# A change to a kernel

A Trainium2 kernel in Tile for eight cores. Each change is traced through the code before it is run; then its result is given, and at the end why.

## The inputs

From the reference program:

~~~python
D_MODEL = 1024
BATCH = 1
SEQ = 1024
DEPTH = 2
HEAD_DIM = 64
A_HEADS = 4
A_WIDTH = A_HEADS * HEAD_DIM
DILATED_PATTERNS = ((128, 1), (512, 4), (2048, 16))
ALIBI_MAX_EXP = 8.0
B_HEADS = 6
B_Q_RANK = 256
B_KV_RANK = 128
B_NOPE = 64
B_ROPE = 32
B_V = 64
B_QK = B_NOPE + B_ROPE
B_WIDTH = B_HEADS * B_V
C_HEADS = 6
C_KV_HEADS = 2
C_WIDTH = C_HEADS * HEAD_DIM
C_KV_WIDTH = C_KV_HEADS * HEAD_DIM
MIX_WIDTH = A_WIDTH + B_WIDTH + C_WIDTH
GRID_W = 64
ROPE_THETA = 10000.0
Q_BLOCK = 128
NORM_EPS = 1e-6
MASK_VALUE = -1e30
IN_SPLITS = (A_WIDTH, A_WIDTH, A_WIDTH, A_WIDTH,
             B_Q_RANK, B_KV_RANK, B_ROPE, B_WIDTH,
             C_WIDTH, C_KV_WIDTH, C_KV_WIDTH, C_WIDTH)
IN_COLS = sum(IN_SPLITS)
kernel_name = 'hybrid_dilated_mla_axial_gqa_encoder'
_drawn_inputs = setup_float32
def setup_float32(seed: int = 0) -> dict:
    key = jax.random.key(0)
    ks = jax.random.split(key, 16)
    def nrm(k, shape, scale):
        return jax.random.normal(k, shape, jnp.float32) * scale
    def gain(k, shape):
        return 1.0 + 0.02 * jax.random.normal(k, shape, jnp.float32)
    return {
        'x': jax.random.normal(ks[0], (BATCH, SEQ, D_MODEL), jnp.float32),
        'norm_g': gain(ks[1], (DEPTH, D_MODEL)),
        'w_in': nrm(ks[2], (DEPTH, D_MODEL, IN_COLS), D_MODEL ** -0.5),
        'a_q_norm_g': gain(ks[3], (DEPTH, HEAD_DIM)),
        'a_k_norm_g': gain(ks[4], (DEPTH, HEAD_DIM)),
        'b_q_lat_norm_g': gain(ks[5], (DEPTH, B_Q_RANK)),
        'b_kv_lat_norm_g': gain(ks[6], (DEPTH, B_KV_RANK)),
        'w_b_q_up': nrm(ks[7], (DEPTH, B_Q_RANK, B_HEADS * B_QK), B_Q_RANK ** -0.5),
        'w_b_kv_up': nrm(ks[8], (DEPTH, B_KV_RANK, B_HEADS * (B_NOPE + B_V)), B_KV_RANK ** -0.5),
        'b_q_norm_g': gain(ks[9], (DEPTH, B_QK)),
        'b_k_norm_g': gain(ks[10], (DEPTH, B_QK)),
        'c_q_norm_g': gain(ks[11], (DEPTH, HEAD_DIM)),
        'c_k_norm_g': gain(ks[12], (DEPTH, HEAD_DIM)),
        'w_out': nrm(ks[13], (DEPTH, MIX_WIDTH, D_MODEL), MIX_WIDTH ** -0.5),
    }
def setup_float32(seed=0):
    import zlib
    import numpy as np
    out = dict(_drawn_inputs(seed))
    spreads = {}
    factors = {'norm_g': 8.0,
     'a_q_norm_g': 8.0,
     'a_k_norm_g': 8.0,
     'b_q_lat_norm_g': 8.0,
     'b_kv_lat_norm_g': 8.0,
     'b_q_norm_g': 8.0,
     'b_k_norm_g': 8.0,
     'c_q_norm_g': 8.0,
     'c_k_norm_g': 8.0}
    for name, (base, spread) in spreads.items():
        noise = np.random.default_rng([zlib.crc32(name.encode()), seed]).standard_normal(out[name].shape)
        drawn = base * np.exp(spread * noise) if base else spread * noise
        out[name] = jnp.asarray(drawn.astype(out[name].dtype))
    for name, factor in factors.items():
        out[name] = (out[name] * factor).astype(out[name].dtype)
    return out
def setup_inputs():
    return {k: jnp.asarray(v).astype(jnp.bfloat16) for k, v in setup_float32(0).items()}
~~~

## The kernel

This version passes the check below.

~~~python
import numpy as np
import concourse.bass as bass
import concourse.tile as tile
from concourse import mybir
F32 = mybir.dt.float32
F16 = mybir.dt.float16
BF16 = mybir.dt.bfloat16
ACT = mybir.ActivationFunctionType
ALU = mybir.AluOpType
AX = mybir.AxisListType
GROUPS = [list(range(8))]
EPS = 1e-6
NEG = -30000.0
def input_shard_spec():
    return {"x": (None, ("core_a", "core_b", "hbm"), None)}
def _tables():
    p = np.arange(128)[:, None, None]
    t = np.arange(15)[None, :, None]
    q = np.arange(128)[None, None, :]
    def f(d):
        d = np.abs(d)
        cnt = (d <= 64) * 1.0 + ((d % 4 == 0) & (d <= 256)) + (d % 16 == 0)
        with np.errstate(divide="ignore"):
            m = np.where(cnt > 0, np.log(np.maximum(cnt, 1)), NEG)
        return m, -d.astype(np.float64)
    m2, dd2 = f(128 * (t - 7) + q - p)
    slopes = 2.0 ** (-8.0 * np.arange(1, 5) / 4)
    bt = np.stack([m2 + s * dd2 for s in slopes], axis=1).astype(np.float32)
    ids = np.eye(128).astype(np.float16)
    tt = np.arange(1024)
    fr = 10000.0 ** (-2.0 * np.arange(16) / 32)
    def cs(pos):
        a = (pos.astype(np.float32)[:, None] * fr.astype(np.float32)[None, :]).astype(np.float64)
        c, s = np.cos(a), np.sin(a)
        return np.concatenate([c, c], 1), np.concatenate([-s, s], 1)
    cb, sb = cs(tt)
    cr, sr = cs(tt // 64)
    cc, sc = cs(tt % 64)
    rope = np.concatenate([cb, sb, cr, cc, sr, sc], 1).astype(np.float32)
    return bt, ids, rope
def kernel(tc, ins, outs):
    nc = tc.nc
    out = outs[0]
    bt_np, ids_np, rope_np = _tables()
    bt_d = nc.inline_tensor(bt_np, name="tab_bt")
    ids_d = nc.inline_tensor(ids_np, name="tab_ids")
    rope_d = nc.inline_tensor(rope_np, name="tab_rope")
    from contextlib import ExitStack
    with ExitStack() as es:
        cp = es.enter_context(tc.sbuf_pool(name="const", bufs=1))
        wp = es.enter_context(tc.sbuf_pool(name="wts", bufs=1))
        kp = es.enter_context(tc.sbuf_pool(name="kv", bufs=1))
        sp = es.enter_context(tc.sbuf_pool(name="work", bufs=2))
        pp = es.enter_context(tc.psum_pool(name="ps", bufs=1))
        def tmp(*shape):
            n = int(np.prod(shape))
            t = sp.tile([128, 576], F32, name="tmp", tag="tmp", bufs=4)
            v = t[:, 0:n]
            if len(shape) == 2:
                v = v.rearrange("p (a b) -> p a b", a=shape[0])
            return v
        def bank(tag, bufs, dt):
            return pp.tile([128, 512] if dt == F32 else [128, 1024], dt, name="ps" + tag, tag=tag, bufs=bufs)
        def psS(dt=F32):
            return bank("S", 3, dt)
        def psT(dt=F32):
            return bank("T", 2, dt)
        turn = [0]
        def psX(dt=F16):
            return bank("X", 1, dt)
        def psO(dt=F32):
            return bank("O", 2, dt)
        def psP():
            turn[0] += 1
            return psX() if turn[0] % 3 == 0 else psO(F16)
        wz = cp.tile([128, 512], BF16, name="wz", tag="xx2")
        nc.vector.memset(wz[:], 0.0)
        junk = wz
        wu = psO()
        for _ in range(13):
            nc.tensor.matmul(wu[:], lhsT=wz[:, 0:128], rhs=wz[:], start=True, stop=True)
        dstA = kp.tile([128, 8 * (512 + 260)], F16, name="dstA")
        dstA2 = kp.tile([128, 8 * 512], F16, name="dstA2")
        dstC = kp.tile([128, 8 * (256 + 130)], F16, name="dstC")
        dstC2 = kp.tile([128, 8 * 256], F16, name="dstC2")
        dstBh = kp.tile([128, 8 * 1024], F16, name="dstBh")
        dstBl = kp.tile([128, 8 * 768], F16, name="dstBl")
        dstBv = kp.tile([128, 8 * 390], F16, name="dstBv")
        nc.vector.memset(dstA2[64:128], 0.0)
        nc.scalar.copy(out=dstC2[64:128].rearrange("p (a b) -> p a b", a=4), in_=wz[64:128].unsqueeze(1).to_broadcast([64, 4, 512]))
        def after(later, earlier):
            tc.add_manual_dep(later.ins, earlier if isinstance(earlier, str) else earlier.ins.name,
                              mybir.DependencyInfo(mybir.DependencyClass.Sync, mybir.DependencyReason.DATA), reason="order")
        def collective(n, outs_):
            return tc.collective(replica_groups=GROUPS, shared_outs=outs_, sems=n)
        dsts = [t[:] for t in (dstC, dstC2, dstA, dstA2, dstBh, dstBl, dstBv)]
        entry0 = ExitStack()
        cc0 = entry0.enter_context(collective(3, dsts))
        ready0 = list(cc0.barrier_signals)[0].name
        nc.scalar.preload_act_table_set("natural_log_exp_and_others")
        xbf = cp.tile([128, 1024], BF16, name="xbf", tag="xx")
        nc.sync.dma_start(out=xbf[:], in_=ins["x"][0])
        ng = {}
        def load_ng(l, eng):
            ng[l] = cp.tile([128, 1024], BF16, name=f"ng{l}", tag="ng")
            eng.dma_start(out=ng[l][:], in_=ins["norm_g"][l:l + 1, :].to_broadcast([128, 1024]))
        load_ng(0, nc.scalar)
        ids = cp.tile([128, 128], F16, name="ids")
        nc.scalar.dma_start(out=ids[:], in_=ids_d[:])
        ident = ids[:]
        identb = cp.tile([128, 128], BF16, name="identb")
        gains = {}
        def load_gain(n, w, eng):
            t = cp.tile([128, 2, w], BF16, name="g_" + n)
            d = eng.dma_start(out=t[:], in_=ins[n][:, :].unsqueeze(0).to_broadcast([128, 2, w]))
            if n in ("a_q_norm_g", "b_q_lat_norm_g"):
                seq(d, ready0)
            gains[n] = t
        RNG = {"KC": (2208, 2464), "B": (1024, 1440), "KA": (256, 768), "QC": (1824, 2208), "QA": (0, 256),
               "GC": (2464, 2848), "GA": (768, 1024), "GB": (1440, 1824)}
        GOFF = {"GC": 0, "GA": 384, "GB": 640}
        gtile = {}
        def load_w(l, names, dep=None):
            r = {}
            win = ins["w_in"][l].rearrange("(k p) c -> p k c", p=128)
            def dma(o, i):
                d = nc.sync.dma_start(out=o, in_=i)
                if dep is not None:
                    after(d, dep)
            for n in names:
                if n == "kvup":
                    t = wp.tile([128, 768], BF16, name="w_kvup")
                    dma(t[:], ins["w_b_kv_up"][l])
                elif n == "qup":
                    t = wp.tile([128, 2, 576], BF16, name="w_qup")
                    dma(t[:], ins["w_b_q_up"][l].rearrange("(k p) c -> p k c", p=128))
                elif n == "out":
                    t = wp.tile([128, 8, 1024], BF16, name="w_o", tag="G16")
                    dma(t[:], ins["w_out"][l].rearrange("(k p) c -> p k c", p=128))
                elif n in GOFF:
                    a, b = RNG[n]
                    if l not in gtile:
                        gtile[l] = wp.tile([128, 8, 1024], BF16, name="w_G", tag="G16")[:]
                    t = gtile[l][:, :, GOFF[n]:GOFF[n] + b - a]
                    dma(t, win[:, :, a:b])
                else:
                    a, b = RNG[n]
                    t = wp.tile([128, 8, b - a], BF16, name="w_" + n)
                    dma(t[:], win[:, :, a:b])
                if n == "B":
                    r["QB"], r["KB"] = t[:, :, 0:256], t[:, :, 256:416]
                r[n] = t
            return r
        def seq(later, earlier):
            tc.add_manual_dep(later.ins, earlier if isinstance(earlier, str) else earlier.ins.name,
                              mybir.DependencyInfo(mybir.DependencyClass.NoSync, mybir.DependencyReason.DATA), reason="order")
        W0 = load_w(0, ["KC"])
        pid = nc.sync.partition_id()
        rope = cp.tile([128, 192], F32, name="rope")
        nc.sync.dma_start(out=rope[:], in_=rope_d[bass.ds(pid * 128, 128), :])
        W0.update(load_w(0, ["QC", "B"]))
        for n, w in (("c_k_norm_g", 64), ("c_q_norm_g", 64), ("b_kv_lat_norm_g", 128), ("b_k_norm_g", 96), ("b_q_norm_g", 96),
                     ("a_k_norm_g", 64), ("a_q_norm_g", 64), ("b_q_lat_norm_g", 256)):
            load_gain(n, w, nc.scalar if n[0] == "c" else nc.gpsimd)
        bt = cp.tile([128, 4, 8, 128], F32, name="bt")
        def bc(ap, shape):
            return ap.to_broadcast(shape)
        tabs = {}
        def make_tabs(l, dep=None, order=None, parts="CBA"):
            def gtt(**kw):
                i = nc.gpsimd.tensor_tensor(**kw)
                if dep is not None:
                    after(i, dep)
                if order is not None:
                    seq(i, order)
            for qk in "kq" if "C" in parts else "":
                cg = cp.tile([128, 64], F32, name=f"cgC{qk}{l}", tag=f"cgC{qk}")
                sg = cp.tile([128, 64], F32, name=f"sgC{qk}{l}", tag=f"sgC{qk}")
                g = gains[f"c_{qk}_norm_g"][:, l, :]
                gtt(out=cg[:], in0=rope[:, 64:128], in1=g, op=ALU.mult)
                gv = g.rearrange("p (a b c) -> p a b c", a=2, b=2)
                sv = sg[:].rearrange("p (a b c) -> p a b c", a=2, b=2)
                rv = rope[:, 128:192].rearrange("p (a b c) -> p a b c", a=2, b=2)
                for b in range(2):
                    gtt(out=sv[:, :, b, :], in0=rv[:, :, b, :], in1=gv[:, :, 1 - b, :], op=ALU.mult)
                tabs["C", qk, l] = (cg, sg)
            for qk in "kq" if "B" in parts else "":
                cgb = cp.tile([128, 96], F32, name=f"cgB{qk}{l}", tag=f"cgB{qk}")
                sgb = cp.tile([128, 32], F32, name=f"sgB{qk}{l}", tag=f"sgB{qk}")
                g = gains[f"b_{qk}_norm_g"][:, l, :]
                if qk == "q":
                    gtt(out=cgb[:, 0:64], in0=gains["b_k_norm_g"][:, l, 0:64], in1=g[:, 0:64], op=ALU.mult)
                gtt(out=cgb[:, 64:96], in0=rope[:, 0:32], in1=g[:, 64:96], op=ALU.mult)
                for b in range(2):
                    gtt(out=sgb[:, 16 * b:16 * b + 16], in0=rope[:, 32 + 16 * b:48 + 16 * b],
                        in1=g[:, 80 - 16 * b:96 - 16 * b], op=ALU.mult)
                tabs["B", qk, l] = (cgb, sgb)
            if "A" in parts:
                ga = cp.tile([128, 64], F32, name=f"gA{l}", tag="gA")
                gtt(out=ga[:], in0=gains["a_k_norm_g"][:, l, :], in1=gains["a_q_norm_g"][:, l, :], op=ALU.mult)
                tabs["A", "q", l] = ga
        QT = {n: cp.tile([128, h, 128], F16, name="T" + n) for n, h in
              (("1C", 6), ("2C", 6), ("1A", 4), ("2A", 4), ("1B", 6), ("2B", 6), ("3B", 6))}
        nc.gpsimd.memset(QT["2C"][64:128], 0.0)
        nc.gpsimd.memset(QT["2A"][64:128], 0.0)
        zA = cp.tile([128, 64 + 16], F16, name="zA")
        zB = cp.tile([128, 96 + 16], F16, name="zB")
        nc.vector.memset(zA[:], 0.0)
        nc.vector.memset(zB[:], 0.0)
        epst = {}
        for m in (1, 64, 96):
            epst[m] = cp.tile([128, 1], F32, name=f"eps{m}")
            nc.vector.memset(epst[m][:], m * EPS)
        def rstd(ss, n, eps):
            r = sp.tile([128, n], F32, name=f"rstd{n}", bufs=4)
            nc.scalar.activation(out=r[:], in_=ss, func=ACT.Ln, bias=eps)
            nc.scalar.activation(out=r[:], in_=r[:], func=ACT.Exp, scale=-0.5)
            return r
        def const_col(shape, cols, val, name):
            t = cp.tile(shape, F16, name=name)
            nc.vector.memset(cols(t), val)
            return t
        last = lambda t: t[:, :, t.shape[2] - 1:]
        srcV = {k: const_col([128, n * 193], lambda t: t[:, n * 128:].rearrange("p (h d) -> p h d", h=n)[:, :, 64:65], 1.0, "src1" + k)
                for k, n in (("C", 2), ("A", 4))}
        VBt = const_col([128, 6, 65], last, 1.0, "VB")
        tokL = {("C", True): const_col([128, 2, 65], last, 1.0, "kLC"), ("A", True): const_col([128, 4, 65], last, 1.0, "kLA"),
                ("B", True): const_col([128, 6, 97], last, 1.0, "kLB"), ("C", False): const_col([128, 6, 65], last, 0.0, "qLC"),
                ("A", False): const_col([128, 4, 65], last, 0.0, "qLA"), ("B", False): const_col([128, 6, 97], last, 0.0, "qLB")}
        def send(cc, n, dst):
            tot = 0
            for d, m in dst:
                tot += cc.remote_dma_broadcast_einops(d, m, remote_sem=cc.sems[n], repeat="R p f -> S p R f")
            cc.wait_inc(cc.sems[n], tot, acquire=[d for d, _ in dst])
            return cc.last_trigger
        def flat(t):
            return t.rearrange("p a b -> p (a b)")
        def sumsq(x, ss):
            nc.scalar.activation(out=tmp(512), in_=x[:, 0:512], func=ACT.Square, accum_out=ss[:, 0:1])
            nc.vector.tensor_tensor_reduce(out=tmp(512), in0=x[:, 512:1024], in1=x[:, 512:1024], scale=1.0, scalar=0.0,
                                           op0=ALU.mult, op1=ALU.add, accum_out=ss[:, 1:2])
        def layer(l, x_in, ssx, W, cc, emit_x, hooks):
            hl = l == 0
            ms = sp.tile([128, 1], F32, name="ms")
            nc.vector.tensor_scalar(out=ms[:], in0=ssx[:, 0:1], scalar1=ssx[:, 1:2], scalar2=1.0 / 1024, op0=ALU.add, op1=ALU.mult)
            rx = rstd(ms[:], 1, epst[1][:])
            hi = sp.tile([128, 1024], F16, name="hhi", tag="hy", bufs=1)
            gx = ng[l]
            hT = sp.tile([128, 8, 128], F16, name="hT", bufs=1)
            if hl:
                lo = sp.tile([128, 1024], F16, name="hlo", tag="P", bufs=3)
                lT = sp.tile([128, 8, 128], F16, name="lT", tag="lTy", bufs=1)
            for j in range(2):
                c = slice(512 * j, 512 * j + 512)
                if hl:
                    hf = tmp(512)
                    nc.vector.scalar_tensor_tensor(out=hf, in0=x_in[:, c], scalar=rx[:], in1=gx[:, c], op0=ALU.mult, op1=ALU.mult)
                    nc.scalar.copy(out=hi[:, c], in_=hf)
                    nc.vector.tensor_sub(lo[:, c], hf, hi[:, c])
                else:
                    nc.vector.scalar_tensor_tensor(out=hi[:, c], in0=x_in[:, c], scalar=rx[:], in1=gx[:, c], op0=ALU.mult, op1=ALU.mult)
                for src, dst in ((hi, hT), (lo, lT)) if hl else ((hi, hT),):
                    ps = psP()
                    for k in range(4):
                        nc.tensor.transpose(ps[:, 128 * k:128 * k + 128], src[:, 512 * j + 128 * k:512 * j + 128 * k + 128], ident)
                    d = flat(dst[:, 4 * j:4 * j + 4, :])
                    if src is hi:
                        first_hT = nc.scalar.copy(out=d, in_=ps[:, 0:512])
                    else:
                        nc.vector.tensor_copy(out=d, in_=ps[:, 0:512])
            hooks[4](first_hT)
            def proj(ps, w, n, lon, pin=None):
                for k in range(8):
                    i = nc.tensor.matmul(ps[:, 0:n], lhsT=hT[:, k, :], rhs=w[:, k, 0:n], start=k == 0, stop=k == 7 and not (hl and lon))
                    if pin is not None and k == 0:
                        seq(i, pin)
                if hl and lon:
                    for k in range(8):
                        i = nc.tensor.matmul(ps[:, 0:lon], lhsT=lT[:, k, :], rhs=w[:, k, 0:lon], start=False, stop=k == 7)
                R.setdefault("pe", []).append(i)
            def head_rms(p3s, nh, d, dim, scaled, eps, pin=None):
                sq = tmp(nh, d)
                h0 = 0
                for p3 in p3s:
                    n = p3.shape[1]
                    a = nc.scalar.activation(out=sq[:, h0:h0 + n, :], in_=p3, func=ACT.Square, scale=1.0 if scaled else dim ** -0.5)
                    if pin is not None:
                        seq(a, pin)
                    h0 += n
                ss = sp.tile([128, nh], F32, name=f"ss{nh}", bufs=4)
                nc.vector.tensor_reduce(out=ss[:], in_=sq, axis=AX.X, op=ALU.add)
                return rstd(ss[:], nh, eps)
            def rbc(r, h0, nh, d):
                return r[:, h0:h0 + nh].unsqueeze(2).to_broadcast([128, nh, d])
            def hbc(t, nh):
                return t.unsqueeze(1).to_broadcast([128, nh, t.shape[1]])
            def swap_halves(eng, o, x, sg, nh, blocks):
                for b in range(2):
                    if blocks == 1:
                        o0, i0 = 16 * b, 16 * (1 - b)
                        eng.tensor_tensor(out=o[:, :, o0:o0 + 16], in0=x[:, :, i0:i0 + 16], in1=hbc(sg[:, o0:o0 + 16], nh), op=ALU.mult)
                    else:
                        ov = o.rearrange("p h (a b c) -> p h a b c", a=2, b=2)[:, :, :, b, :]
                        xv = x.rearrange("p h (a b c) -> p h a b c", a=2, b=2)[:, :, :, 1 - b, :]
                        gv = sg[:].rearrange("p (a b c) -> p a b c", a=2, b=2)[:, :, b, :]
                        eng.tensor_tensor(out=ov, in0=xv, in1=gv.unsqueeze(1).to_broadcast([128, nh, 2, 16]), op=ALU.mult)
            def split_key(kr, nh, L, H):
                nc.scalar.copy(out=H[:], in_=kr.unsqueeze(2).to_broadcast([128, nh, 2, 64]))
                nc.vector.tensor_sub(L[:, :, 0:64], kr, H[:, :, 0, :])
            def transposes(ps, src3, nh, rows):
                for h in range(nh):
                    i = nc.tensor.transpose(ps[0:rows, 128 * h:128 * h + 128], src3[:, h], ident)
                R.setdefault("pe", []).append(i)
            R = {}
            order = "CAB"
            def keys64(kind, nk, wname, vcol, dst, dst2):
                n = 128 * nk
                ps = psS()
                proj(ps, W[wname], n, 64 * nk, R["pe"][-1] if kind == "A" else None)
                yield
                s1 = srcV[kind]
                V = s1[:, nk * 128:].rearrange("p (h d) -> p h d", h=nk)
                k3 = ps[:, 0:64 * nk].rearrange("p (h d) -> p h d", h=nk)
                r = head_rms([k3], nk, 64, 64, False, epst[1][:], R.get("QCh") if kind == "A" else None)
                nc.scalar.copy(out=V[:, :, 0:64], in_=ps[:, vcol:vcol + 64 * nk].rearrange("p (h d) -> p h d", h=nk))
                L = tokL[kind, True]
                H = sp.tile([128, nk, 2, 64], F16, name=f"{kind}H", tag=f"tokH{nk}", bufs=1) if hl else None
                if kind == "C" or hl:
                    kr = tmp(nk, 64)
                    nc.vector.tensor_tensor(out=kr, in0=k3, in1=rbc(r, 0, nk, 64), op=ALU.mult)
                    if kind == "C":
                        t2 = tmp(nk, 64)
                        cg, sg = tabs["C", "k", l]
                        swap_halves(nc.vector, t2, kr, sg, nk, 2)
                        nc.vector.tensor_tensor(out=kr, in0=kr, in1=hbc(cg[:], nk), op=ALU.mult)
                        nc.vector.tensor_add(kr if hl else L[:, :, 0:64], kr, t2)
                    if hl:
                        split_key(kr, nk, L, H)
                else:
                    nc.vector.tensor_tensor(out=L[:, :, 0:64], in0=k3, in1=rbc(r, 0, nk, 64), op=ALU.mult)
                yield
                s2 = sp.tile([65, nk * 128], F16, name=f"src2{kind}", bufs=1)
                pl = psP()
                transposes(pl, L, nk, 65)
                d2 = dst2[:, 0:8 * nk * 128].rearrange("p (r f) -> p r f", r=8)
                if hl:
                    transposes(pl[:, 512:], H[:].rearrange("p h a b -> p h (a b)"), nk, 128)
                    nc.scalar.copy(out=s1[:, 0:nk * 128], in_=pl[:, 512:512 + nk * 128])
                    nc.vector.tensor_copy(out=s2[:], in_=pl[0:65, 0:nk * 128])
                    d1 = dst[:, 0:8 * nk * 193].rearrange("p (r f) -> p r f", r=8)
                    R["t" + kind] = send(cc, order.index(kind), [(d1, s1[:]), (d2[0:65], s2[:])])
                    R["k" + kind] = d1, d2, d1[:, :, nk * 128:]
                else:
                    nc.vector.tensor_copy(out=s2[:], in_=pl[0:65, 0:nk * 128])
                    d1 = dst[:, 0:8 * nk * 65].rearrange("p (r f) -> p r f", r=8)
                    R["t" + kind] = send(cc, order.index(kind), [(d1, s1[:, nk * 128:]), (d2[0:65], s2[:])])
                    R["k" + kind] = None, d2, d1
                yield
            def latent(psl, rl, g, n):
                nk = n // 128
                hi_ = sp.tile([128, n], F16, name="lath", tag=f"lath{n}", bufs=1)
                if not hl:
                    nc.vector.scalar_tensor_tensor(out=hi_[:], in0=psl, scalar=rl[:], in1=g, op0=ALU.mult, op1=ALU.mult)
                    return [hi_]
                lf = tmp(n)
                lo_ = sp.tile([128, n], F16, name="latl", tag=f"latl{n}", bufs=1)
                nc.vector.scalar_tensor_tensor(out=lf, in0=psl, scalar=rl[:], in1=g, op0=ALU.mult, op1=ALU.mult)
                nc.scalar.copy(out=hi_[:], in_=lf)
                nc.vector.tensor_sub(lo_[:], lf, hi_[:])
                return [hi_, lo_]
            def latent_T(parts, n, bank_=psP):
                nk = n // 128
                px = bank_()
                for i, s in enumerate(parts):
                    for k in range(nk):
                        c = (i * nk + k) * 128
                        nc.tensor.transpose(px[:, c:c + 128], s[:, 128 * k:128 * k + 128], ident)
                T = sp.tile([128, len(parts) * nk, 128], F16, name="latT", tag=f"latT{n}", bufs=1)
                nc.vector.tensor_copy(out=flat(T[:]), in_=px[:, 0:len(parts) * nk * 128])
                return [[T[:, i * nk + k, :] for k in range(nk)] for i in range(len(parts))]
            def split96(k, L):
                H = sp.tile([128, 6, 96], F16, name="tokBH", bufs=1)
                nc.scalar.copy(out=H[:], in_=k)
                nc.gpsimd.tensor_sub(L[:, :, 0:96], k, H[:])
                return H
            def keysB():
                ps = psS()
                proj(ps, W["KB"], 160, 160)
                yield
                sse = sp.tile([128, 2], F32, name="sse")
                nc.scalar.activation(out=junk[:, 0:128], in_=ps[:, 0:128], func=ACT.Square, scale=128 ** -0.5, accum_out=sse[:, 0:1])
                nc.scalar.activation(out=junk[:, 128:160], in_=ps[:, 128:160], func=ACT.Square, scale=96 ** -0.5, accum_out=sse[:, 1:2])
                r = rstd(sse[:, 0:1], 1, epst[1][:])
                parts = latent(ps[:, 0:128], r, gains["b_kv_lat_norm_g"][:, l, :], 128)
                pe = sp.tile([128, 1, 32], F32, name="pe", bufs=1)
                nc.scalar.copy(out=pe[:, 0, :], in_=ps[:, 128:160])
                epe = sp.tile([128, 1], F32, name="epe")
                nc.gpsimd.tensor_scalar(out=epe[:], in0=sse[:, 1:2], scalar1=EPS, scalar2=None, op0=ALU.add)
                cg, sg = tabs["B", "k", l]
                per = sp.tile([128, 1, 32], F32, name="per", bufs=1)
                swap_halves(nc.gpsimd, per, pe, sg, 1, 1)
                nc.gpsimd.tensor_tensor(out=pe[:, 0, :], in0=pe[:, 0, :], in1=cg[:, 64:96], op=ALU.mult)
                nc.gpsimd.tensor_tensor(out=per[:, 0, :], in0=pe[:, 0, :], in1=per[:, 0, :], op=ALU.add)
                yield
                latT = latent_T(parts, 128)
                pus = []
                for hh in range(2):
                    pu = psS()
                    for i in range(len(latT)):
                        nc.tensor.matmul(pu[:, 0:384], lhsT=latT[i][0], rhs=W["kvup"][:, 384 * hh:384 * hh + 384],
                                         start=i == 0, stop=i == len(latT) - 1)
                    pus.append(pu[:, 0:384].rearrange("p (h d) -> p h d", h=3))
                yield
                sq = tmp(6, 64)
                for hh in range(2):
                    nc.scalar.activation(out=sq[:, 3 * hh:3 * hh + 3, :], in_=pus[hh][:, :, 0:64], func=ACT.Square, scale=96 ** -0.5)
                ss = sp.tile([128, 6], F32, name="ss6", bufs=4)
                nc.vector.tensor_reduce(out=ss[:], in_=sq, axis=AX.X, op=ALU.add)
                for hh in range(2):
                    nc.scalar.copy(out=VBt[:, 3 * hh:3 * hh + 3, 0:64], in_=pus[hh][:, :, 64:128])
                r = rstd(ss[:], 6, epe[:])
                L = tokL["B", True]
                kb = sp.tile([128, 6, 96], F32, name="kb", tag="tmpq", bufs=1)[:] if hl else L
                for hh in range(2):
                    h3 = slice(3 * hh, 3 * hh + 3)
                    nc.vector.tensor_tensor(out=kb[:, h3, 0:64], in0=pus[hh][:, :, 0:64], in1=rbc(r, 3 * hh, 3, 64), op=ALU.mult)
                nc.gpsimd.tensor_tensor(out=kb[:, :, 64:96], in0=per[:].to_broadcast([128, 6, 32]), in1=rbc(r, 0, 6, 32), op=ALU.mult)
                yield
                if hl:
                    H = split96(kb, L)
                yield
                sl = sp.tile([97, 768], F16, name="srcBl", bufs=1)
                dl = dstBl[0:97].rearrange("p (r f) -> p r f", r=8)
                dv = dstBv[:].rearrange("p (r f) -> p r f", r=8)
                dh = None
                if hl:
                    sh = sp.tile([96, 768], F16, name="srcBh", bufs=1)
                    px = psX()
                    transposes(px, H, 6, 96)
                    nc.scalar.copy(out=sh[:], in_=px[0:96, 0:768])
                    dh = dstBh[0:96, 0:6144].rearrange("p (r f) -> p r f", r=8)
                yield
                px = psX()
                transposes(px, L, 6, 97)
                nc.vector.tensor_copy(out=sl[:], in_=px[0:97, 0:768])
                R["tB"] = send(cc, 2, ([(dh, sh[:])] if hl else []) + [(dl, sl[:]), (dv, flat(VBt[:]))])
                R["kB"] = dh, dl, dv
                hooks[2](R["tB"])
                yield
            def queries64(kind, nh, wname):
                ps = psS()
                proj(ps, W[wname], 64 * nh, 64 * nh)
                q3 = ps[:, 0:64 * nh].rearrange("p (h d) -> p h d", h=nh)
                if kind == "A":
                    qr = sp.tile([128, nh, 64], F32, name="qrA", bufs=1)[:]
                    nc.scalar.copy(out=qr, in_=q3)
                    q3 = qr
                yield
                if kind == "C":
                    qr = tmp(nh, 64)
                r = head_rms([q3], nh, 64, 64, True, epst[64][:])
                if kind == "A":
                    yield
                L = tokL[kind, False]
                fin = qr if hl else L[:, :, 0:64]
                nc.vector.tensor_tensor(out=qr, in0=q3, in1=rbc(r, 0, nh, 64), op=ALU.mult)
                if kind == "C":
                    t2 = tmp(nh, 64)
                    cg, sg = tabs["C", "q", l]
                    swap_halves(nc.vector, t2, qr, sg, nh, 2)
                    nc.vector.tensor_tensor(out=qr, in0=qr, in1=hbc(cg[:], nh), op=ALU.mult)
                    nc.vector.tensor_add(fin, qr, t2)
                else:
                    nc.vector.tensor_tensor(out=fin, in0=qr, in1=hbc(tabs["A", "q", l][:], nh), op=ALU.mult)
                    yield
                if hl:
                    H = sp.tile([128, nh, 2, 64], F16, name=f"{kind}H", tag=f"tokH{nh}", bufs=1)
                    R["Q%sh" % kind] = nc.scalar.copy(out=H[:, :, 0, :], in_=qr)
                    (nc.vector if kind == "C" else nc.gpsimd).tensor_sub(H[:, :, 1, :], qr, H[:, :, 0, :])
                yield
                T1, T2 = QT["1" + kind], QT["2" + kind]
                px = psP() if kind == "C" else psX()
                if hl:
                    transposes(px, H[:].rearrange("p h a b -> p h (a b)"), nh, 128)
                    nc.scalar.copy(out=flat(T1[:]), in_=px[:, 0:nh * 128])
                    nc.gpsimd.tensor_copy(out=flat(T2[0:64]), in_=flat(T1[0:64]))
                else:
                    transposes(px, L, nh, 65)
                    nc.scalar.copy(out=flat(T2[0:65]), in_=px[0:65, 0:nh * 128])
                R["q" + kind] = T1, T2
                yield
            def queriesB():
                ps = psS()
                proj(ps, W["QB"], 256, 256)
                lq = flat(sp.tile([128, 6, 96], F32, name="lq", tag="tmpq", bufs=1)[:])[:, 0:256]
                nc.scalar.copy(out=lq, in_=ps[:, 0:256])
                yield
                ss = sp.tile([128, 1], F32, name="ssq")
                nc.scalar.activation(out=junk[:, 0:256], in_=lq, func=ACT.Square, scale=1.0 / 16, accum_out=ss[:])
                r = rstd(ss[:], 1, epst[1][:])
                yield
                parts = latent(lq, r, gains["b_q_lat_norm_g"][:, l, :], 256)
                yield
                qT = latent_T(parts, 256, psX)
                yield
                q = sp.tile([128, 6, 96], F32, name="qb", tag="tmpq", bufs=1)[:]
                for j in range(2):
                    pu = psS()
                    ops = [(qT[i][k], k) for i in range(len(qT)) for k in range(2)]
                    for n, (a, k) in enumerate(ops):
                        nc.tensor.matmul(pu[:, 0:288], lhsT=a, rhs=W["qup"][:, k, 288 * j:288 * j + 288], start=n == 0, stop=n == len(ops) - 1)
                    nc.scalar.copy(out=q[:, 3 * j:3 * j + 3, :], in_=pu[:, 0:288].rearrange("p (h d) -> p h d", h=3))
                yield
                sq = tmp(6, 96)
                nc.scalar.activation(out=sq, in_=q, func=ACT.Square)
                ss = sp.tile([128, 6], F32, name="ss6", bufs=4)
                nc.vector.tensor_reduce(out=ss[:], in_=sq, axis=AX.X, op=ALU.add)
                yield
                r = rstd(ss[:], 6, epst[96][:])
                nc.vector.tensor_tensor(out=q, in0=q, in1=rbc(r, 0, 6, 96), op=ALU.mult)
                cg, sg = tabs["B", "q", l]
                t2 = tmp(6, 32)
                L = tokL["B", False]
                fin = q if hl else L
                swap_halves(nc.gpsimd, t2, q[:, :, 64:96], sg, 6, 1)
                nc.gpsimd.tensor_tensor(out=q[:, :, 64:96], in0=q[:, :, 64:96], in1=hbc(cg[:, 64:96], 6), op=ALU.mult)
                yield
                nc.vector.tensor_tensor(out=fin[:, :, 0:64], in0=q[:, :, 0:64], in1=hbc(cg[:, 0:64], 6), op=ALU.mult)
                nc.vector.tensor_add(fin[:, :, 64:96], q[:, :, 64:96], t2)
                yield
                if hl:
                    H = split96(q, L)
                yield
                T1, T2, T3 = QT["1B"], QT["2B"], QT["3B"]
                px = psX()
                if hl:
                    transposes(px, H, 6, 96)
                    nc.scalar.copy(out=flat(T1[0:96]), in_=px[0:96, 0:768])
                    nc.gpsimd.tensor_copy(out=flat(T2[0:96]), in_=flat(T1[0:96]))
                    yield
                    px = psX()
                    transposes(px, L[:, :, 0:96], 6, 96)
                    nc.scalar.copy(out=flat(T3[0:96]), in_=px[0:96, 0:768])
                else:
                    transposes(px, L, 6, 97)
                    nc.scalar.copy(out=flat(T2[0:97]), in_=px[0:97, 0:768])
                    yield
                R["qB"] = T1[0:96], T2[0:97], T3[0:96]
                yield
            def gate(kind, wname, n):
                ps = psS()
                proj(ps, W[wname], n, 0)
                z = sp.tile([128, 384], F32, name="gz", bufs=1)[:, 0:n]
                nc.vector.tensor_scalar(out=z, in0=ps[:, 0:n], scalar1=-40.0, scalar2=None, op0=ALU.max)
                yield
                e = tmp(n)
                nc.scalar.activation(out=e, in_=z, func=ACT.Exp, scale=-1.0)
                nc.scalar.activation(out=e, in_=e, func=ACT.Ln, bias=1.0)
                nc.scalar.activation(out=e, in_=e, func=ACT.Exp, scale=-1.0)
                sg = sp.tile([128, n], F16, name=f"sg{kind}", bufs=1)
                nc.gpsimd.tensor_tensor(out=sg[:], in0=e, in1=z, op=ALU.mult)
                R["g" + kind] = sg
                yield
            KC = keys64("C", 2, "KC", 128, dstC, dstC2)
            KB = keysB()
            KA = keys64("A", 4, "KA", 256, dstA, dstA2)
            QC = queries64("C", 6, "QC")
            QA = queries64("A", 4, "QA")
            QB = queriesB()
            for g in (KC, KC, QC, KB, KC):
                next(g)
            hooks[5](R["tC"])
            hooks[0](R["tC"])
            for g in (KB, QC, KB, KA, QC, KA, KB):
                next(g)
            GC, GA, GB = gate("C", "GC", 384), gate("A", "GA", 256), gate("B", "GB", 384)
            y = sp.tile([128, 1024], F16, name="y", tag="hy", bufs=1)
            YC = {"C": 640, "A": 0, "B": 256}
            mx, PA, PT, po, first = {}, {}, {}, {}, []
            def S(u):
                kind, h = u
                T = R["q" + kind]
                K1, K2, V = R["k" + kind]
                kh = h // 3 if kind == "C" else h
                if kind == "A":
                    prs = [(T[1], K2)] + ([(T[0], K1)] if hl else [])
                    m2 = sp.tile([128, 2], F32, name="mA2", bufs=3)
                    us = []
                else:
                    prs = [(T[0], K1) if hl else (T[1], K2)]
                    m2 = sp.tile([128, 2], F32, name="mx2", bufs=3)
                for j in range(2):
                    ps = psS()
                    for n, (a, b) in enumerate(prs):
                        i = nc.tensor.matmul(ps[:], lhsT=a[:, h, :], rhs=b[:, 4 * j:4 * j + 4, 128 * kh:128 * kh + 128], start=n == 0, stop=n == len(prs) - 1)
                        if not first:
                            first.append(i)
                            for p in R["pe"]:
                                seq(i, p)
                    if kind == "A":
                        u_ = tmp(512)
                        nc.vector.tensor_tensor_reduce(out=u_, in0=ps[:], in1=flat(bt[:, h, 4 * j:4 * j + 4]), scale=-1.0,
                                                       scalar=3.0e38, op0=ALU.add, op1=ALU.min, accum_out=m2[:, j:j + 1])
                        us.append(u_)
                    else:
                        nc.vector.tensor_reduce(out=m2[:, j:j + 1], in_=ps[:], axis=AX.X, op=ALU.max, negate=True)
                if kind == "A":
                    m = sp.tile([128, 1], F32, name="mA", bufs=3)
                    nc.vector.tensor_tensor(out=m[:], in0=m2[:, 0:1], in1=m2[:, 1:2], op=ALU.min)
                    PA[h] = us, m
                else:
                    zt, zo = (zB, 96) if kind == "B" else (zA, 64)
                    nc.vector.tensor_tensor(out=zt[:, zo + h:zo + h + 1], in0=m2[:, 0:1], in1=m2[:, 1:2], op=ALU.min)
            def EA(h):
                us, m = PA[h]
                P = sp.tile([128, 1024], F16, name="PA", tag="PA", bufs=2)
                for j in range(2):
                    nc.scalar.activation(out=P[:, 512 * j:512 * j + 512], in_=us[j], func=ACT.Exp, scale=-1.0, bias=m[:])
                PA[h] = P
            def Z(kind, a, b):
                zt, zo = (zB, 96) if kind == "B" else (zA, 64)
                px = psX()
                for i, h in enumerate(range(a, b + 1)):
                    nc.tensor.transpose(px[0:zo + 1, 128 * i:128 * i + 128], zt[:, h:h + zo + 1], ident)
                nc.scalar.copy(out=flat(R["q" + kind][1][zo:zo + 1, a:b + 1, :]), in_=px[zo:zo + 1, 0:128 * (b + 1 - a)])
            def T(u):
                kind, h = u
                P = sp.tile([128, 1024], F16, name="P", tag="P", bufs=3)
                PT[u] = P
                if kind == "A":
                    px = psX()
                    for kt in range(8):
                        nc.tensor.transpose(px[:, 128 * kt:128 * kt + 128], PA[h][:, 128 * kt:128 * kt + 128], ident)
                    if h % 2:
                        nc.vector.tensor_copy(out=P[:], in_=px[:])
                    else:
                        nc.scalar.copy(out=P[:], in_=px[:])
                    return
                qT = R["q" + kind]
                K1, K2, V = R["k" + kind]
                kh = h // 3 if kind == "C" else h
                cs = slice(128 * kh, 128 * kh + 128)
                for j in range(2):
                    pt = psT()
                    for k in range(4):
                        kt = 4 * j + k
                        prs = [(K2[:, kt, cs], qT[1][:, h, :])]
                        if hl:
                            if kind == "B":
                                prs = [(K1[:, kt, cs], qT[0][:, h, :]), (K1[:, kt, cs], qT[2][:, h, :])] + prs
                            else:
                                prs = [(K1[:, kt, cs], qT[0][:, h, :])] + prs
                        for n, (a, b) in enumerate(prs):
                            nc.tensor.matmul(pt[:, 128 * k:128 * k + 128], lhsT=a, rhs=b, start=n == 0, stop=n == len(prs) - 1)
                    nc.scalar.activation(out=P[:, 512 * j:512 * j + 512], in_=pt[:], func=ACT.Exp)
            def V(u):
                kind, h = u
                po[u] = psO()
                kh = h // 3 if kind == "C" else h
                vals = R["k" + kind][2]
                for kt in range(8):
                    nc.tensor.matmul(po[u][:, 0:65], lhsT=PT[u][:, 128 * kt:128 * kt + 128],
                                     rhs=vals[:, kt, 65 * kh:65 * kh + 65], start=kt == 0, stop=kt == 7)
            def F(u):
                kind, h = u
                p = po[u][:, 0:65]
                rec = sp.tile([128, 1], F32, name="rec1", bufs=3)
                nc.vector.reciprocal(out=rec[:], in_=p[:, 64:65])
                c = YC[kind] + 64 * h
                nc.vector.scalar_tensor_tensor(out=y[:, c:c + 64], in0=p[:, 0:64], scalar=rec[:],
                                               in1=R["g" + kind][:, 64 * h:64 * h + 64], op0=ALU.mult, op1=ALU.mult)
            yTs = []
            pso = []
            def O(*ks):
                if not yTs:
                    yTs.append(sp.tile([128, 8, 128], F16, name="yT", tag="lTy", bufs=1))
                yT = yTs[0]
                px = psX()
                for i, k in enumerate(ks):
                    nc.tensor.transpose(px[:, 128 * i:128 * i + 128], y[:, 128 * k:128 * k + 128], ident)
                nc.scalar.copy(out=flat(yT[:, ks[0]:ks[0] + len(ks), :]), in_=px[:, 0:128 * len(ks)])
                start = not pso
                if start:
                    pso.extend([psS(), psS()])
                for j in range(2):
                    c = slice(512 * j, 512 * j + 512)
                    if start and hl:
                        nc.tensor.matmul(pso[j][:], lhsT=identb[:], rhs=x_in[:, c], start=True, stop=False)
                    for n, k in enumerate(ks):
                        nc.tensor.matmul(pso[j][:], lhsT=yT[:, k, :], rhs=W["out"][:, k, c], start=start and not hl and n == 0, stop=k == 4)
            PLAN = """SC0 KA SC1 KB QA SC2 KB QB ZC01 TC0 QA SC3 KB QB TC1 QA VC0 GC QB ZC23 SC4 QA QB TC2 VC1 GC QA SC5 QB FC0 TC3 VC2 FC1 QB
                      SA0 ZC45 TC4 VC3 FC2 QB EA0 SA1 TC5 VC4 FC3 QB EA1 GA TA0 VC5 FC4 QB SA2 GA TA1 VA0 FC5 QB EA2 GB
                      SA3 TA2 VA1 FA0 QB EA3 GB SB0 TA3 VA2 FA1 H SB1 VA3 FA2 SB2 ZB01 TB0 FA3 SB3 TB1 VB0 SB4 ZB23
                      TB2 VB1 FB0 SB5 TB3 VB2 FB1 ZB45 O567 TB4 VB3 FB2 O01 TB5 VB4 FB3 O23 VB5 FB4 FB5 O4"""
            steps = {"S": S, "T": T, "V": V, "F": F}
            gens = {"KA": KA, "KB": KB, "QA": QA, "QB": QB, "GA": GA, "GB": GB, "GC": GC}
            E = mybir.EngineType
            with tc.manual_schedule(engines={E.PE, E.Activation, E.DVE}):
                for w in PLAN.split():
                    if w in gens:
                        next(gens[w])
                    elif w == "H":
                        hooks[3]()
                    elif w[0] == "E":
                        EA(int(w[2]))
                    elif w[0] == "O":
                        O(*map(int, w[1:]))
                    elif w[0] == "Z":
                        Z(w[1], int(w[2]), int(w[3]))
                    else:
                        steps[w[0]]((w[1], int(w[2])))
                return emit_x(pso, x_in)
        ss0 = cp.tile([128, 2], F32, name="ss0")
        sumsq(xbf, ss0)
        x1 = cp.tile([128, 1024], F32, name="x1")
        ss1 = cp.tile([128, 2], F32, name="ss1")
        def emit_x1(pso, xin):
            nc.scalar.activation(out=junk[:], in_=pso[0][:], func=ACT.Square, accum_out=ss1[:, 0:1])
            nc.vector.tensor_copy(out=x1[:, 512:1024], in_=pso[1][:])
            nc.vector.tensor_tensor_reduce(out=tmp(512), in0=pso[1][:], in1=x1[:, 512:1024], scale=1.0, scalar=0.0,
                                           op0=ALU.mult, op1=ALU.add, accum_out=ss1[:, 1:2])
            nc.scalar.copy(out=x1[:, 0:512], in_=pso[0][:])
        x2 = cp.tile([128, 1024], BF16, name="x2", tag="xx")
        def emit_x2(pso, xin):
            for j in range(2):
                nc.vector.tensor_add(x2[:, 512 * j:512 * j + 512], pso[j][:], xin[:, 512 * j:512 * j + 512])
        W1 = {}
        nop = lambda *a: None
        make_tabs(0, parts="C")
        def hookC(t):
            W0.update(load_w(0, ["QA", "qup", "GC", "GA", "GB"], t))
            after(nc.sync.dma_start(out=bt[:], in_=bt_d[:, :, bass.ds(7 - pid, 8), :]), t)
        def hookB(t):
            hold.append(t)
        hold = []
        def hookM():
            W0.update(load_w(0, ["out"], hold[0]))
            W1.update(load_w(1, ["KC", "QC", "B", "kvup", "KA", "QA", "qup"], hold[0]))
            load_ng(1, nc.sync)
            make_tabs(1)
            nc.vector.tensor_copy(out=identb[:], in_=ident)
        layer(0, xbf, ss0, W0, cc0, emit_x1, (hookC, nop, hookB, hookM, lambda t: W0.update(load_w(0, ["kvup", "KA"], t)),
                                                 lambda t: make_tabs(0, order=t, parts="BA")))
        entry0.close()
        gtile[1] = dstBh[:].bitcast(BF16).rearrange("p (k c) -> p k c", k=8)
        W1.update(load_w(1, ["GC", "GA", "GB"]))
        with collective(3, [t[:] for t in (dstC, dstC2, dstA, dstA2, dstBl, dstBv)]) as cc:
            layer(1, x1, ss1, W1, cc, emit_x2,
                  (nop, nop, lambda t: W1.update(load_w(1, ["out"], t)), nop, nop, nop))
        every = [W1["KA"][:], bt[:, 0:2].rearrange("p a b c -> p (a b c)").bitcast(BF16).rearrange("p (r f) -> p r f", r=8)]
        with collective(2, every) as cc:
            for j in range(2):
                send(cc, j, [(every[j], x2[:, 512 * j:512 * j + 512])])
                nc.sync.dma_start(out=out[0].rearrange("(r p) (j f) -> p j r f", r=8, j=2)[:, j], in_=every[j])
~~~

## The check

Each version is built for the chip and then run in the instruction-level simulator with its race detector on. The run must end, and the outputs must be finite and agree with the reference within bounds. A version can fail by a data race, a semaphore race, a deadlock, NaN or inf, wrong values, a read of memory that it has not written, or a refusal by the build. The simulator fills memory that was never written with NaN and refuses most reads of bytes that still belong to an earlier tile. Tile gives a tile its slot at its first write; tiles of one tag take their slots in the order in which the code first writes them, while other ready work may be reordered; a deadlock over slots is found when the kernel is built.

## Change 1, to the kernel above

~~~diff
--- before.py
+++ after.py
@@ -688,27 +688,33 @@
                         nc.tensor.matmul(pso[j][:], lhsT=identb[:], rhs=x_in[:, c], start=True, stop=False)
                     for n, k in enumerate(ks):
                         nc.tensor.matmul(pso[j][:], lhsT=yT[:, k, :], rhs=W["out"][:, k, c], start=start and not hl and n == 0, stop=k == 4)
-            PLAN = """SC0 KA SC1 KB QA SC2 KB QB ZC01 TC0 QA SC3 KB QB TC1 QA VC0 GC QB ZC23 SC4 QA QB TC2 VC1 GC QA SC5 QB FC0 TC3 VC2 FC1 QB
-                      SA0 ZC45 TC4 VC3 FC2 QB EA0 SA1 TC5 VC4 FC3 QB EA1 GA TA0 VC5 FC4 QB SA2 GA TA1 VA0 FC5 QB EA2 GB
-                      SA3 TA2 VA1 FA0 QB EA3 GB SB0 TA3 VA2 FA1 H SB1 VA3 FA2 SB2 ZB01 TB0 FA3 SB3 TB1 VB0 SB4 ZB23
-                      TB2 VB1 FB0 SB5 TB3 VB2 FB1 ZB45 O567 TB4 VB3 FB2 O01 TB5 VB4 FB3 O23 VB5 FB4 FB5 O4"""
-            steps = {"S": S, "T": T, "V": V, "F": F}
-            gens = {"KA": KA, "KB": KB, "QA": QA, "QB": QB, "GA": GA, "GB": GB, "GC": GC}
+            U = [(k, h) for k, n in (("C", 6), ("A", 4), ("B", 6)) for h in range(n)]
+            FILL = {-3: (KA, QB), -2: (KB, QA, QB), -1: (KB, QA, QB), 0: (KB, QA, QB, GC), 1: (QA, QB, GC), 2: (QA, QB), 3: (QB,),
+                    4: (QB,), 5: (QB, GA), 6: (QB, QB, GA), 8: (GB,), 9: (GB, hooks[3])}
+            OUT = {13: (5, 6, 7), 14: (0, 1), 16: (2, 3), 17: (4,)}
             E = mybir.EngineType
             with tc.manual_schedule(engines={E.PE, E.Activation, E.DVE}):
-                for w in PLAN.split():
-                    if w in gens:
-                        next(gens[w])
-                    elif w == "H":
-                        hooks[3]()
-                    elif w[0] == "E":
-                        EA(int(w[2]))
-                    elif w[0] == "O":
-                        O(*map(int, w[1:]))
-                    elif w[0] == "Z":
-                        Z(w[1], int(w[2]), int(w[3]))
-                    else:
-                        steps[w[0]]((w[1], int(w[2])))
+                for i in range(-3, 18):
+                    unit = lambda k: U[k] if 0 <= k < 16 else ("", 0)
+                    if unit(i - 2)[0]:
+                        F(U[i - 2])
+                    if unit(i + 3)[0] in ("C", "B"):
+                        S(U[i + 3])
+                    if unit(i + 2)[0] == "A":
+                        S(U[i + 2])
+                    k, h = unit(i + 1)
+                    if k in ("C", "B") and h % 2 == 0:
+                        Z(k, h, h + 1)
+                    if unit(i)[0]:
+                        T(U[i])
+                    if unit(i - 1)[0]:
+                        V(U[i - 1])
+                    if unit(i + 1)[0] == "A":
+                        EA(h)
+                    if i in OUT:
+                        O(*OUT[i])
+                    for f in FILL.get(i, ()):
+                        f() if callable(f) else next(f)
                 return emit_x(pso, x_in)
         ss0 = cp.tile([128, 2], F32, name="ss0")
         sumsq(xbf, ss0)
~~~

### Trace

1. The diff, in order.
   - The `PLAN` string, `steps` and `gens` go.
   - `U` lists 16 units: C0-C5 are 0-5, A0-A3 are 6-9, B0-B5 are 10-15.
   - `FILL` sets after which loop index each generator step and `hooks[3]` is issued. It touches the pool tags of those steps, among them `S`, `X`, `O`, `tmp`, `tmpq`, `tokH…`, `G16`.
   - `OUT` places the four `O` calls (tags `X`, `S`, `lTy`).
   - The loop `for i in range(-3, 18)` issues F, S, Z, T, V, EA, O and the fills under the same `manual_schedule` of PE, Activation and DVE. It touches, among others, tags `S`, `T`, `X`, `O`, `P`, `PA`, `tmp`, `mA`, `mA2`, `mx2` and the rows that `Z` writes.

2. Python level. `"" in ("C", "B")` is a tuple test, so the filler `("", 0)` is false. A generator is not callable, so `f() if callable(f) else next(f)` splits them rightly. `hooks[3]` is `hookM` or `nop`, and both accept no argument. The helpers bind their own `i`, `k` and `h`. Closed.

3. Step counts. Before the loop, KC has 3 steps, QC 3, KA 2 and KB 4 (one in the first list, three in the second).
   - KA has 3 yields; `FILL` gives one at -3.
   - KB has 7; `FILL` gives three, at -2, -1 and 0.
   - QA has 5, given at -2 to 2.
   - QB has 11: one each from -3 to 5 is nine, and two at 6 make eleven.
   - GC gets 0 and 1, GA 5 and 6, GB 8 and 9.

   No `StopIteration` arises, and every generator finishes.

4. Loop by hand.
   - i=-3: `S(C0)`, then KA, QB. i=-2: `S(C1)`, then KB, QA, QB. i=-1: `S(C2)`, `Z(C,0,1)`, then KB, QA, QB.
   - i=1: `S(C4)`, `Z(C,2,3)`, `T(C1)`, `V(C0)`. i=3: `F(C1)`, `Z(C,4,5)`, `T(C3)`, `V(C2)`.
   - i=7: `F(C5)`, `S(B0)`, `S(A3)`, `T(A1)`, `V(A0)`, `EA(2)`.
   - i=13: `F(B1)`, `Z(B,4,5)`, `T(B3)`, `V(B2)`, `O(5,6,7)`. i=17: `F(B5)`, `O(4)`.

   Is any result read before its producer? `S(A0)` at 4 follows QA's end at 2, and `S(B0)` at 7 follows QB's end at 6. `F(C0)` at 2 follows GC's end at 1, `F(A0)` at 8 follows GA's at 6, and `F(B0)` at 12 follows GB's at 9. `O(2,3)` at 16 needs B0-B3, and `F(B3)` was at 15. Each `Z(a,b)` comes after both its S calls and before its T. In layer 1 `S` reads row 64 or 96 of T2, and `Z` writes only heads whose S has been issued. Closed.

5. PSUM tags. `O` (2 slots): F of unit i-2 precedes V of unit i-1, so at most one older bank is held. `S` (3 slots): `pso` takes two at 13, and the last `S` was `S(B5)` at 12. `X` (1 slot) and `T` (2 slots) are evacuated inside the step that fills them. Closed.

6. Tag `tmp`, 4 slots. `S(A0)` at 4 takes two while QB's `t2`, taken at step 7 (i=3), is live. QB step 8 at the end of i=4 reads `t2` on DVE before `S(A1)` at 5, so `S(A1)` fills four. `EA(0)` at 5 frees two before `S(A2)` at 6. At 7, `S(A3)` may wait for GA's `e`; its reader is a GpSimd product fed by ACT instructions already issued at 6. No cycle. `PA`, `mA` and `P` hold at most two live tiles each.

7. `hookM` at 9 comes after GB's projection at 8, so `w_o` in tag `G16` waits only for issued readers. `make_tabs(1)` overwrites tables whose readers ended with QB at 6. `identb` is written at 9 and read at 13. Closed.

8. Tag `tmpq`, `bufs=1`. Three tiles share it: `kb = sp.tile([128, 6, 96], F32, name="kb", tag="tmpq", bufs=1)[:] if hl else L` in KB, then `lq` and `q` in QB. When is `kb` last read relative to the first write of `lq`?
   - KB's yields: 1 after the projection, 2 after `per`, 3 after the `pus` matmuls, 4 after `kb` is written, 5 after `H = split96(kb, L)`.
   - On entry to the loop KB stands at yield 4. With `hl` true, `kb` is written and still owed two reads: `nc.scalar.copy(out=H[:], in_=k)` on ACT and `nc.gpsimd.tensor_sub(L[:, :, 0:96], k, H[:])`.
   - The old plan ran `SC1 KB … SC2 KB QB`: KB step 5 preceded QB step 1.
   - The new order gives QB step 1 at i=-3 and KB step 5 at i=-2.

   QB step 1 issues `nc.scalar.copy(out=lq, in_=ps[:, 0:256])` on ACT, the first write of `lq`. It needs the only `tmpq` slot, held by `kb` until both reads finish.

9. Can the reads of `kb` overtake? The copy into `H` is also an ACT instruction, and the manual schedule, whose engines include `E.Activation`, fixes ACT's order as issued: `lq` copy first, `H` copy later. The Trainium skill's PSUM page also states that ScalarE's queue is strict FIFO. So the `lq` copy waits for `kb`'s release, and that release waits for an ACT copy standing behind it. The GpSimd subtraction needs `H` and is stuck too. The cycle is independent of data and timing.

10. Could an exit exist? `lq` has no other slot. `kb` is not `L` in layer 0, because `hl = l == 0`. Layer 1 would be free, since there `kb` is `L`, but layer 0 comes first.

11. Weighing: steps 2 to 7 close. Step 8 leaves a circular wait over the single `tmpq` slot in layer 0, certain on every schedule that keeps ACT's issued order. The forecast is a deadlock, expected to be found when the kernel is built.

Verdict before the run: it deadlocks (chance of passing: 4 in 100).

### Result

The version deadlocked.

~~~text
concourse.bass_interp.DeadlockException: Deadlock detected!
Tile cgBq1_1152 (needed by I-1154, InstTensorTensor from kernel.py::171) is waiting for a slot of tag 'cgBq' of pool 'const' (bufs=1); all of that tag's slots are held by cgBq0_357.
Tile sgBq1_1153 (needed by I-1156, InstTensorTensor from kernel.py::171) is waiting for a slot of tag 'sgBq' of pool 'const' (bufs=1); all of that tag's slots are held by sgBq0_358.
Tile gA1_1158 (needed by I-1159, InstTensorTensor from kernel.py::171) is waiting for a slot of tag 'gA' of pool 'const' (bufs=1); all of that tag's slots are held by gA0_363.
Tile lq_519 (needed by I-520, InstTensorCopy from kernel.py::496) is waiting for a slot of tag 'tmpq' of pool 'work' (bufs=1); all of that tag's slots are held by kb_472.
If the tiles on a line above must be live at the same time, raise bufs= for their tag or give some of them another tag.
Core 0, ins I-530, InstTensorCopy from kernel.py::383 deadlocked waiting for instruction I-520, InstTensorCopy from kernel.py::496 to start in instruction I-530
Core 0, ins I-531, InstTensorTensor from kernel.py::384 deadlocked waiting for instruction I-530, InstTensorCopy from kernel.py::383 to complete in instruction I-531
Core 0, ins I-550, InstTensorCopy from kernel.py::456 deadlocked waiting for instruction I-530, InstTensorCopy from kernel.py::383 to start in instruction I-550
Core 0, ins I-552, InstActivation from kernel.py::499 deadlocked waiting for instruction I-520, InstTensorCopy from kernel.py::496 to complete in instruction I-552
Core 0, ins I-552, InstActivation from kernel.py::499 deadlocked waiting for instruction I-550, InstTensorCopy from kernel.py::456 to start in instruction I-552
Core 0, ins I-554, InstActivation from kernel.py::216 deadlocked waiting for instruction I-552, InstActivation from kernel.py::499 to complete in instruction I-554
[cut]
~~~

## Trying a fix

Step 8 of the trace found it: lq_519 waits for the tmpq slot of kb_472, while I-530, the copy into H, waits for I-520, the lq copy, to start. The fifth KB step must precede the first QB step, so the first line of FILL needs the repair.

~~~diff
--- before.py
+++ after.py
@@ -690,5 +690,5 @@
                         nc.tensor.matmul(pso[j][:], lhsT=yT[:, k, :], rhs=W["out"][:, k, c], start=start and not hl and n == 0, stop=k == 4)
             U = [(k, h) for k, n in (("C", 6), ("A", 4), ("B", 6)) for h in range(n)]
-            FILL = {-3: (KA, QB), -2: (KB, QA, QB), -1: (KB, QA, QB), 0: (KB, QA, QB, GC), 1: (QA, QB, GC), 2: (QA, QB), 3: (QB,),
+            FILL = {-3: (KA, KB, QB), -2: (KB, QA, QB), -1: (KB, QA, QB), 0: (QA, QB, GC), 1: (QA, QB, GC), 2: (QA, QB), 3: (QB,),
                     4: (QB,), 5: (QB, GA), 6: (QB, QB, GA), 8: (GB,), 9: (GB, hooks[3])}
             OUT = {13: (5, 6, 7), 14: (0, 1), 16: (2, 3), 17: (4,)}
~~~

Both reads of kb are now issued before lq is written, so its slot can be released. KB still gets three steps and QB eleven, and QB keeps its places, so the counts of tmp stand. The other steps of KB move one index earlier; their X banks are evacuated at once and the send of B still follows that of A. The waits on cgBq, sgBq and gA lie downstream. A hidden second fault is the remaining risk, and looks small. Chance of passing: 90 in 100.

The patched version passed the check.

The pass confirms that the layer 0 cycle is gone and that no second fault stood behind it in this order. The wait lines on `cgBq`, `sgBq` and `gA` needed no mending of their own. The patched version was not run on a chip. The patch cures the fault for the check and keeps the loop, `U`, `OUT` and the other entries of `FILL`. It gives up only KB's later places, its three steps now coming one index earlier. Starting QB at -2, behind KB step 5, would be another place to mend.

## Why change 1 failed

The deciding rule comes from the code: a tag with `bufs=1` has one slot, and `manual_schedule` keeps Activation in the issued order. A reader of the old tile that is issued on that engine behind the first write of the next tile can then never run. Before the change, `SC1 KB QA SC2 KB QB` in `PLAN` protected these lines, since it put KB step 5 ahead of QB's start.

On a chip. The build stops while the instructions are being ordered, so no program exists and nothing reaches a chip.

The trace in hindsight. The forecast was right, and by the real cause. Steps 8 and 9 decided it, and both hold.

The recount agrees: KB has 4+3=7 steps, QB has 9+2=11, `S(A0)` is at 4 and `F(B0)` at 12.

Step 9 rested partly on a reading of `manual_schedule`, whose code is not printed. The message settles it, since it shows one Activation instruction waiting for another to start.

Steps 5 to 7 (tags `S`, `O`, `tmp`, `G16`) were not tested by the failing run, which stopped earlier. The patched version, which differs only in when three KB steps are issued, supports their conclusions for its own order.

To carry over. When generator steps are reordered under a manual schedule, list the tiles sharing each tag across generators. Where a new tile takes an old tile's slot, check that no reader of the old tile, and nothing such a reader needs, is issued behind the first write of the new tile on the same in-order engine.
